# A change to a kernel

A Trainium2 kernel in Tile for eight cores. Each change is traced through the code before it is run; then its result is given, and at the end why.

## The inputs

From the reference program:

~~~python
D_MODEL = 1024
BATCH = 1
SEQ = 256
DEPTH = 2
HEAD_DIM = 64
ROT_DIM = HEAD_DIM // 4
ROPE_THETA = 500000.0
DIFF_HEADS = 4
DIFF_VDIM = 2 * HEAD_DIM
SB_HEADS = 8
MOBA_HEADS = 8
MOBA_BLOCK = 256
MOBA_TOPK = 3
MOBA_Q_CHUNK = 64
Q_BLOCK = 128
FFN_DIM = 2816
NORM_EPS = 1e-6
DIFF_QK_W = DIFF_HEADS * 2 * HEAD_DIM
DIFF_W = DIFF_HEADS * DIFF_VDIM
SB_W = SB_HEADS * HEAD_DIM
MOBA_W = MOBA_HEADS * HEAD_DIM
IN_SIZES = (DIFF_QK_W, DIFF_QK_W, DIFF_W, SB_W, SB_W, SB_W, MOBA_W, MOBA_W, MOBA_W, D_MODEL, D_MODEL, D_MODEL)
IN_W = 3 * (DIFF_QK_W + DIFF_QK_W // 2) + 3 * SB_W + 3 * MOBA_W - 3 * (DIFF_QK_W // 2) + 3 * D_MODEL - 3 * DIFF_QK_W + DIFF_QK_W * 2 + DIFF_W
kernel_name = "hybrid_diff_stickbreak_moba_macaron"
_drawn_inputs = setup_float32
def setup_float32(seed: int = 0) -> dict:
    key = jax.random.key(0)
    ks = jax.random.split(key, 24)
    f32 = jnp.float32
    def nrm(k, shape, fan_in):
        return jax.random.normal(k, shape, f32) * (fan_in ** -0.5)
    def gain(k, shape):
        return 1.0 + 0.02 * jax.random.normal(k, shape, f32)
    L, D = DEPTH, D_MODEL
    return {
        "x": jax.random.normal(ks[0], (BATCH, SEQ, D), f32),
        "w_in": nrm(ks[1], (L, D, IN_W), D),
        "w_diff_o": nrm(ks[2], (L, DIFF_W, D), DIFF_W),
        "w_sb_o": nrm(ks[3], (L, SB_W, D), SB_W),
        "w_moba_o": nrm(ks[4], (L, MOBA_W, D), MOBA_W),
        "w_out": nrm(ks[5], (L, D, D), D),
        "lam_q1": 0.1 * jax.random.normal(ks[6], (L, HEAD_DIM), f32),
        "lam_k1": 0.1 * jax.random.normal(ks[7], (L, HEAD_DIM), f32),
        "lam_q2": 0.1 * jax.random.normal(ks[8], (L, HEAD_DIM), f32),
        "lam_k2": 0.1 * jax.random.normal(ks[9], (L, HEAD_DIM), f32),
        "diff_norm_g": gain(ks[10], (L, DIFF_VDIM)),
        "ffn1_wg": nrm(ks[11], (L, D, FFN_DIM), D),
        "ffn1_wu": nrm(ks[12], (L, D, FFN_DIM), D),
        "ffn1_wd": nrm(ks[13], (L, FFN_DIM, D), FFN_DIM),
        "ffn2_wg": nrm(ks[14], (L, D, FFN_DIM), D),
        "ffn2_wu": nrm(ks[15], (L, D, FFN_DIM), D),
        "ffn2_wd": nrm(ks[16], (L, FFN_DIM, D), FFN_DIM),
        "g_ffn1_pre": gain(ks[17], (L, D)),
        "g_ffn1_post": gain(ks[18], (L, D)),
        "g_mix_pre": gain(ks[19], (L, D)),
        "g_mix_post": gain(ks[20], (L, D)),
        "g_ffn2_pre": gain(ks[21], (L, D)),
        "g_ffn2_post": gain(ks[22], (L, D)),
    }
def setup_float32(seed=0):
    import zlib
    import numpy as np
    out = dict(_drawn_inputs(seed))
    spreads = {}
    factors = {'lam_q2': 3.227,
     'diff_norm_g': 3.524,
     'g_ffn1_post': 3.798,
     'g_mix_post': 2.82,
     'g_ffn2_pre': 4.358,
     'g_ffn2_post': 18.982}
    for name, (base, spread) in spreads.items():
        noise = np.random.default_rng([zlib.crc32(name.encode()), seed]).standard_normal(out[name].shape)
        drawn = base * np.exp(spread * noise) if base else spread * noise
        out[name] = __import__('jax').numpy.asarray(drawn.astype(out[name].dtype))
    for name, factor in factors.items():
        out[name] = (out[name] * factor).astype(out[name].dtype)
    return out
def setup_inputs():
    return {k: jnp.asarray(v).astype(jnp.bfloat16) for k, v in setup_float32(0).items()}
~~~

## The kernel

This version passes the check below.

~~~python
import math
import numpy as np
import ml_dtypes
import concourse.bass as bass
import concourse.tile as tile
from concourse import mybir
BF = mybir.dt.bfloat16
F16 = mybir.dt.float16
F32 = mybir.dt.float32
AF = mybir.ActivationFunctionType
OP = mybir.AluOpType
AX = mybir.AxisListType
GROUPS = [list(range(8))]
NEG = -1e30
EPS = 1e-6
DEPTH = 3
WT_READY = {("f", 0, 1): 9.0, ("m", 0): 19.0, ("f", 0, 2): 36.0}
ALL = ("core_a", "core_b", "hbm")
def input_shard_spec():
    return {
        "ffn1_wg": (None, None, ALL),
        "ffn1_wu": (None, None, ALL),
        "ffn1_wd": (None, ALL, None),
        "ffn2_wg": (None, None, ALL),
        "ffn2_wu": (None, None, ALL),
        "ffn2_wd": (None, ALL, None),
        "w_diff_o": (None, None, ALL),
        "w_sb_o": (None, None, ALL),
        "w_moba_o": (None, None, ALL),
        "w_out": (None, ALL, None),
    }
def _tables():
    ident = np.eye(128, dtype=np.float32)
    q = np.arange(128)[:, None]
    k = np.arange(128)[None, :]
    causal = np.where(k <= q, 0.0, NEG)
    strict = np.where(q < k, 0.0, NEG)
    negtri = np.where(q >= k, -1.0, 0.0)
    stack = np.concatenate([np.eye(64), np.eye(64)], 0)
    shared = np.concatenate([ident, causal, strict, negtri, stack], 1)
    percore = np.zeros((8, 128, 64 + 128 + 16), np.float32)
    for r in range(8):
        par = r % 2
        for j in range(64):
            percore[r, 64 * par + j, j] = 1.0
        qq = (64 * par + (np.arange(128) % 64))[:, None]
        percore[r, :, 64:192] = np.where(np.arange(128)[None, :] <= qq, 0.0, NEG)
        for j in range(16):
            percore[r, 16 * r + j, 192 + j] = 1.0
    inv = 500000.0 ** (-np.arange(0, 16, 2, dtype=np.float32) / np.float32(16))
    ang = np.arange(256, dtype=np.float32)[:, None] * inv[None, :].astype(np.float32)
    cos, sin = np.cos(ang), np.sin(ang)
    c = np.ones((256, 8, 2, 8), np.float32)
    s = np.zeros((256, 8, 2, 8), np.float32)
    for h in (0, 1, 2, 3, 4, 6):
        c[:, h, 0], c[:, h, 1] = cos, cos
        s[:, h, 0], s[:, h, 1] = -sin, sin
    rope = np.stack([c, s], 1).reshape(2, 128, 256).transpose(1, 0, 2).reshape(128, 512)
    bf = ml_dtypes.bfloat16
    return shared.astype(bf), percore.astype(bf), np.ascontiguousarray(rope, dtype=np.float32)
def kernel(tc, ins, outs):
    nc = tc.nc
    out = outs[0]
    pid = nc.sync.partition_id()
    shared_np, percore_np, rope_np = _tables()
    t_shared = nc.inline_tensor(shared_np, name="tab_shared")
    t_core = nc.inline_tensor(percore_np, name="tab_core")
    t_rope = nc.inline_tensor(rope_np, name="tab_rope")
    with (
        tc.tile_pool(name="const", bufs=1) as cp,
        tc.tile_pool(name="w", bufs=1) as wp,
        tc.tile_pool(name="act", bufs=1) as ap,
        tc.tile_pool(name="ew", bufs=2) as ep,
        tc.tile_pool(name="small", bufs=1) as sp,
        tc.psum_pool(name="big", bufs=5) as pb,
        tc.psum_pool(name="red", bufs=2) as pr,
        tc.psum_pool(name="dmy", bufs=1) as pd,
        nc.allow_non_contiguous_dma(reason="column slices of replicated weights"),
    ):
        xin = []
        for hf in range(2):
            xt = cp.tile([128, 1024], BF, name=f"xin{hf}")
            nc.sync.dma_start(out=xt[:], in_=ins["x"][0, 128 * hf:128 * hf + 128, :])
            xin.append(xt)
        core = cp.tile([128, 208], BF, name="core")
        nc.sync.dma_start(out=core[:], in_=t_core[bass.ds(pid, 1), :, :].rearrange("o p f -> p (o f)"))
        shared = cp.tile([128, 576], BF, name="shared")
        nc.scalar.dma_start(out=shared[:], in_=t_shared[:, :])
        gn = {}
        for nm in ("g_ffn1_pre", "g_ffn1_post", "g_mix_pre", "g_mix_post", "g_ffn2_pre", "g_ffn2_post"):
            g = cp.tile([128, 2, 8], BF, name=nm)
            nc.scalar.dma_start(out=g[:], in_=ins[nm][:, :].rearrange("l (p k) -> p l k", k=8))
            gn[nm] = g
        chain = []
        def wload(dst, src):
            i = nc.sync.dma_start(out=dst, in_=src)
            if len(chain) >= DEPTH:
                tc.add_manual_dep(i.ins, chain[-DEPTH].ins.name,
                                  mybir.DependencyInfo(mybir.DependencyClass.Sync, mybir.DependencyReason.DATA), reason="pace weight loads")
            chain.append(i)
        def load_ffn(l, f):
            wg = wp.tile([128, 8, 352], BF, name=f"wg{l}{f}")
            wu = wp.tile([128, 8, 352], BF, name=f"wu{l}{f}")
            wd = wp.tile([128, 3, 1024], BF, name=f"wd{l}{f}")
            for t, nm in ((wg, "wg"), (wu, "wu")):
                src = ins[f"ffn{f}_{nm}"][l].rearrange("(p k) c -> p k c", k=8)
                for k0 in (0, 2, 4, 6):
                    wload(t[:, k0:k0 + 2, :], src[:, k0:k0 + 2, :])
            src = ins[f"ffn{f}_wd"][l]
            for j in range(2):
                wload(wd[:, j, :], src[128 * j:128 * j + 128, :])
            wload(wd[0:96, 2, :], src[256:352, :])
            return wg, wu, wd
        def load_mix(l):
            win = wp.tile([128, 8, 1152], BF, name=f"win{l}")
            src = ins["w_in"][l].rearrange("(p k) c -> p k c", k=8)
            hpar = pid // 2
            def piece(dst, sec, off, n):
                for c in range(0, n, 64):
                    wload(win[:, :, dst + c:dst + c + 64], src[:, :, bass.ds(off + sec + c, 64)])
            piece(0, 0, hpar * 128, 128)
            piece(128, 512, hpar * 128, 128)
            piece(256, 3072, pid * 64, 64)
            piece(320, 1536, pid * 64, 64)
            piece(384, 3584, pid * 64, 64)
            piece(448, 2048, pid * 64, 64)
            piece(512, 1024, hpar * 128, 128)
            piece(640, 2560, pid * 64, 64)
            piece(704, 4096, pid * 64, 64)
            for j in range(3):
                piece(768 + 128 * j, 4608 + 1024 * j, pid * 128, 128)
            wo = wp.tile([128, 4, 128], BF, name=f"wo{l}")
            wload(wo[:], ins["w_diff_o"][l].rearrange("(h p) c -> p h c", p=128))
            wo2 = wp.tile([128, 2, 8, 128], BF, name=f"wo2{l}")
            nc.gpsimd.memset(wo2[64:128, 0], 0.0)
            nc.gpsimd.memset(wo2[0:64, 1], 0.0)
            wload(wo2[0:64, 0], ins["w_sb_o"][l].rearrange("(h p) c -> p h c", p=64))
            wload(wo2[64:128, 1], ins["w_moba_o"][l].rearrange("(h p) c -> p h c", p=64))
            wout = wp.tile([128, 1024], BF, name=f"wout{l}")
            wload(wout[:], ins["w_out"][l])
            return win, (wo, wo2), wout
        W = {}
        W["f", 0, 1] = load_ffn(0, 1)
        rope = cp.tile([128, 2, 2, 8, 2, 8], F32, name="rope")
        nc.sync.dma_start(out=rope[:].rearrange("p h c a b d -> p (h c a b d)"), in_=t_rope[:, :])
        lam4 = cp.tile([128, 2, 4, 64], BF, name="lam4")
        for i, nm in enumerate(("lam_q1", "lam_k1", "lam_q2", "lam_k2")):
            nc.sync.dma_start(out=lam4[:, :, i, :], in_=ins[nm][:, :].partition_broadcast(128))
        gd_raw = cp.tile([128, 2], BF, name="gd_raw")
        nc.sync.dma_start(out=gd_raw[:], in_=ins["diff_norm_g"][:, :].rearrange("l p -> p l"))
        W["m", 0] = load_mix(0)
        W["f", 0, 2] = load_ffn(0, 2)
        W["f", 1, 1] = load_ffn(1, 1)
        W["m", 1] = load_mix(1)
        W["f", 1, 2] = load_ffn(1, 2)
        ident = shared[:, 0:128]
        causal = shared[:, 128:256]
        strict = shared[:, 256:384]
        negtri = shared[:, 384:512]
        stackI = shared[:, 512:576]
        sel = core[:, 0:64]
        maskd = core[:, 64:192]
        selown = core[:, 192:208]
        onesD = cp.tile([128, 128], BF, name="onesD")
        nc.vector.memset(onesD[:], 1.0 / 1024)
        ones128 = cp.tile([128, 128], BF, name="ones128")
        nc.vector.memset(ones128[:], 1.0 / 128)
        negones = cp.tile([128, 128], BF, name="negones")
        nc.vector.memset(negones[:], -1.0)
        epsc = cp.tile([128, 1], F32, name="epsc")
        nc.vector.memset(epsc[:], EPS)
        warm = cp.tile([128, 2], F32, name="warm")
        nc.vector.memset(warm[:], 1.0)
        nc.scalar.preload_act_table_set("natural_log_exp_and_others")
        nc.scalar.activation(warm[:, 0:1], warm[:, 1:2], AF.Ln)
        coef = []
        gdiff = []
        for l in range(2):
            li = 0.8 - 0.6 * math.exp(-0.3 * l)
            pr_ = sp.tile([128, 2, 64], F32, name="lamp")
            nc.vector.tensor_mul(pr_[:], lam4[:, l, 0:4:2, :], lam4[:, l, 1:4:2, :])
            ls = sp.tile([128, 2], F32, name="lams")
            nc.vector.tensor_reduce(ls[:], pr_[:], AX.X, OP.add)
            le = sp.tile([128, 2], F32, name="lame")
            nc.scalar.activation(le[:], ls[:], AF.Exp)
            cf = cp.tile([128, 1], F32, name=f"coef{l}")
            lamt = sp.tile([128, 1], F32, name="lamt")
            nc.vector.tensor_sub(lamt[:], le[:, 0:1], le[:, 1:2])
            nc.vector.tensor_scalar(cf[:], lamt[:], li, -1.0, OP.add, OP.mult)
            nc.vector.memset(cf[0:64, :], 1.0)
            coef.append(cf)
            gd = cp.tile([128, 1], F32, name=f"gd{l}")
            nc.vector.tensor_scalar(gd[:], gd_raw[:, l:l + 1], 1.0 - li, None, OP.mult)
            gdiff.append(gd)
        gpost = {}
        for nm in ("g_ffn1_post", "g_mix_post", "g_ffn2_post"):
            g = cp.tile([128, 2, 8], F32, name=nm + "s")
            nc.vector.tensor_scalar(g[:], gn[nm][:], 1.0 if nm == "g_mix_post" else 0.5, None, OP.mult)
            gpost[nm] = g
        xres = [cp.tile([128, 8, 16], F32, name=f"xres{hf}") for hf in range(2)]
        def bcast_g(gtile, l, n):
            return gtile[:, l, :].unsqueeze(2).to_broadcast([128, 8, n])
        def sigm(e):
            nc.vector.tensor_scalar(e, e, 1e18, None, OP.min)
            nc.scalar.activation(e, e, AF.Ln, bias=1.0)
            nc.scalar.activation(e, e, AF.Exp, scale=-1.0)
        def rsqrt(dst, src, scale=1.0):
            nc.scalar.activation(dst[:], src, AF.Ln, bias=epsc[:, 0:1], scale=scale)
            nc.scalar.activation(dst[:], dst[:], AF.Exp, scale=-0.5)
        def send(hf, dst, src, kind, pattern, sizes=None):
            with tc.collective(replica_groups=GROUPS, shared_outs=[dst], sems=1, stream=f"h{hf}") as cc:
                (r,) = cc.sems
                inc = cc.remote_dma_broadcast_einops(dst, src, remote_sem=r, sizes=sizes, **{kind: pattern})
                cc.wait_inc(r, inc, acquire=[dst])
        def first_norm(hf):
            xt = xin[hf]
            junk = ap.tile([128, 1024], BF, name="junk")
            ss = sp.tile([128, 1], F32, name="ss0")
            nc.scalar.activation(junk[:], xt[:], AF.Square, accum_out=ss[:])
            rs = sp.tile([128, 1], F32, name="rs0")
            rsqrt(rs, ss[:], 1.0 / 1024)
            xs = ap.tile([128, 1024], BF, name="xs0")
            nc.vector.tensor_scalar(xs[:], xt[:], rs[:, 0:1], None, OP.mult)
            xsv = xs[:].rearrange("t (p k) -> t k p", k=8)
            xtv = xt[:].rearrange("t (p k) -> t k p", k=8)
            xn = ap.tile([128, 8, 16, 8], BF, name=f"xn{hf}")
            for b in range(2):
                pt = pb.tile([128, 4, 128], F32, name="big")
                for k in range(4):
                    nc.tensor.matmul(pt[:, k, :], xsv[:, 4 * b + k, :], ident, start=True, stop=True)
                o = xn[:, :, :, 4 * b:4 * b + 4].rearrange("p r t k -> p k r t")
                gb = gn["g_ffn1_pre"][:, 0, 4 * b:4 * b + 4]
                if b == 0:
                    nc.vector.tensor_tensor(o.rearrange("p k r t -> p k r t"), pt[:].rearrange("p k (r t) -> p k r t", t=16),
                                            gb.unsqueeze(2).unsqueeze(3).to_broadcast([128, 4, 8, 16]), OP.mult)
                else:
                    for k in range(4):
                        gk = ep.tile([128, 1], F32, name="gk")
                        nc.vector.tensor_copy(gk[:], gn["g_ffn1_pre"][:, 0, 4 + k:5 + k])
                        nc.scalar.activation(xn[:, :, :, 4 + k], pt[:, k, :].rearrange("p (r t) -> p r t", t=16), AF.Copy, scale=gk[:, 0:1])
            po = pr.tile([128, 512], F32, name="red")[:, 0:128].rearrange("p (k t) -> p k t", t=16)
            for k in range(8):
                nc.tensor.matmul(po[:, k, :], xtv[:, k, :], selown, start=True, stop=True)
            nc.vector.tensor_copy(xres[hf][:], po)
            return xn
        def reduce_norm(hf, st, gpost_n, l, nxt):
            yr = st["yr"]
            T = yield (st["t"] + 2.9, 0.53)
            red = pr.tile([128, 512], F32, name="red")
            po = red[:, 0:128].rearrange("p (k t) -> p k t", t=16)
            for r in range(8):
                nc.tensor.matmul(red[:, 0:128], ident, yr[:, r].rearrange("p k t -> p (k t)"), start=r == 0, stop=r == 7)
            sq = sp.tile([128, 8, 16], BF, name=f"sq{hf}")
            nc.scalar.activation(sq[:], po, AF.Square)
            t1 = sp.tile([128, 8, 16], F32, name=f"t1{hf}")
            nc.vector.tensor_tensor(t1[:], po, bcast_g(gpost[gpost_n], l, 16), OP.mult)
            T = yield (T + 0.53 + 0.5, 0.2)
            for k in range(8):
                nc.tensor.matmul(red[:, 128:144], onesD[:], sq[:, k, :], start=k == 0, stop=k == 7)
            r1 = sp.tile([128, 16], F32, name=f"r1{hf}")
            rsqrt(r1, red[:, 128:144])
            t2 = sp.tile([128, 8, 16], F32, name=f"t2{hf}")
            nc.vector.tensor_tensor(t2[:], t1[:], r1[:].unsqueeze(1).to_broadcast([128, 8, 16]), OP.mult)
            xf = sp.tile([128, 16, 8], BF, name=f"xo{hf}")
            xfv = xf[:].rearrange("p t k -> p k t")
            if nxt is None:
                nc.vector.tensor_add(xfv, xres[hf][:], t2[:])
                st["t"] = T + 0.2 + 1.4 + 2.0
            else:
                nc.vector.tensor_add(xres[hf][:], xres[hf][:], t2[:])
                sq2 = sp.tile([128, 8, 16], BF, name=f"sq2{hf}")
                nc.scalar.activation(sq2[:], xres[hf][:], AF.Square)
                xg = sp.tile([128, 8, 16], F32, name=f"xg{hf}")
                nc.vector.tensor_tensor(xg[:], xres[hf][:], bcast_g(gn[nxt[0]], nxt[1], 16), OP.mult)
                T = yield (T + 0.2 + 1.9, 0.2)
                for k in range(8):
                    nc.tensor.matmul(red[:, 144:160], onesD[:], sq2[:, k, :], start=k == 0, stop=k == 7)
                r2 = sp.tile([128, 16], F32, name=f"r2{hf}")
                rsqrt(r2, red[:, 144:160])
                nc.vector.tensor_tensor(xfv, xg[:], r2[:].unsqueeze(1).to_broadcast([128, 8, 16]), OP.mult)
                st["t"] = T + 0.2 + 1.0 + 2.0
            xn = ap.tile([128, 8, 16, 8], BF, name=f"xn{hf}")
            send(hf, xn[:], xf[:], "repeat", "R p t k -> S p R t k")
            st["xn"] = xn
        def y_part(pys, j, n, lhs, rhs):
            for b in range(2):
                for k in range(4):
                    nc.tensor.matmul(pys[b][:, k, :], lhs(4 * b + k), rhs, start=j == 0 and k == 0, stop=j == n - 1 and k == 3, skip_group_check=True)
        def y_send(hf, st, pys, T):
            ys = ap.tile([128, 8, 8, 16], BF, name=f"ys{hf}")
            for b in range(2):
                o = ys[:, :, 4 * b:4 * b + 4, :].rearrange("p r k t -> p k r t")
                i = pys[b][:].rearrange("p k (r t) -> p k r t", t=16)
                if b == 0:
                    nc.scalar.copy(o[:], i[:])
                else:
                    nc.vector.tensor_copy(o[:], i[:])
            yr = ap.tile([128, 8, 8, 16], BF, name=f"yr{hf}")
            send(hf, yr[:], ys[:], "rearrange", "R p S k t -> S p R k t")
            st["yr"] = yr
            st["t"] = T
        def ffn(hf, st, l, f):
            wg, wu, wd = W["f", l, f]
            xn = st["xn"]
            hts, ends = [], []
            for j in range(3):
                T = yield (max(st["t"], WT_READY.get(("f", l, f), 0)), 1.06)
                ends.append(T + 1.06)
                m = 128 if j < 2 else 96
                gu = pb.tile([128, 4, 128], F32, name="big")
                for i, w in enumerate((wg, wu)):
                    for k in range(8):
                        nc.tensor.matmul(gu[0:m, i, :], w[:, k, 128 * j:128 * j + m], xn[:, :, :, k].rearrange("p r t -> p (r t)"), start=k == 0, stop=k == 7)
                e = ep.tile([128, 128], F32, name=f"e{hf}")
                nc.scalar.activation(e[0:m, :], gu[0:m, 0, :], AF.Exp, scale=-1.0)
                t = ep.tile([128, 128], F32, name=f"sg{hf}")
                u = ep.tile([128, 128], F32, name=f"u{hf}")
                sigm(e[0:m, :])
                nc.vector.tensor_copy(u[0:m, :], gu[0:m, 1, :])
                nc.vector.tensor_tensor(t[0:m, :], gu[0:m, 0, :], u[0:m, :], OP.mult)
                h = ap.tile([128, 128], BF, name=f"h{hf}{j}")
                nc.vector.tensor_tensor(h[0:m, :], t[0:m, :], e[0:m, :], OP.mult)
                hts.append(h[0:m, :])
            pys = []
            for j in range(3):
                T = yield (ends[j] + 1.7, 0.53)
                if j == 0:
                    pys = [pb.tile([128, 4, 128], F32, name="big") for b in range(2)]
                y_part(pys, j, 3, lambda k: wd[0:128 if j < 2 else 96, j, k::8], hts[j])
            y_send(hf, st, pys, T + 0.53)
        mixst = {}
        qd = [cp.tile([128, 128], BF, name=f"qd{i}") for i in range(2)]
        qm = [cp.tile([128, 128], BF, name=f"qm{i}") for i in range(2)]
        qs = [cp.tile([128, 128], BF, name=f"qs{i}") for i in range(2)]
        for i in range(2):
            nc.gpsimd.memset(qd[i][:], 0.0)
            nc.gpsimd.memset(qm[i][:], 0.0)
            nc.gpsimd.memset(qs[i][:], 0.0)
        def mixer(hf, st, l):
            win, (wo, wo2), wout = W["m", l]
            xn = st["xn"]
            if hf == 0:
                KT = ap.tile([128, 2, 2, 128], BF, name="KT")
                V = ap.tile([128, 2, 256], BF, name="V")
                mixst[l] = (KT, V)
            KT, V = mixst[l]
            nk = hf + 1
            wr = WT_READY.get(("m", l), 0)
            T = yield (max(st["t"], wr), 2.1)
            pq = pb.tile([128, 512], F32, name="big")
            for k in range(8):
                nc.tensor.matmul(pq[:], xn[:, :, :, k].rearrange("p r t -> p (r t)"), win[:, k, 0:512], start=k == 0, stop=k == 7)
            Tq = T + 2.1
            yield (wr + 3, 1.05)
            pv = pb.tile([128, 512], F32, name="big")
            for k in range(8):
                nc.tensor.matmul(pv[:, 0:256], xn[:, :, :, k].rearrange("p r t -> p (r t)"), win[:, k, 512:768], start=k == 0, stop=k == 7)
            qk = ap.tile([128, 8, 64], BF, name=f"qk{hf}")
            pq8 = pq[:].rearrange("p (h d) -> p h d", d=64)
            nc.scalar.copy(qk[:, :, 16:64], pq8[:, :, 16:64])
            ra = sp.tile([128, 8, 16], F32, name=f"ra{hf}")
            rb = sp.tile([128, 8, 16], F32, name=f"rb{hf}")
            C = rope[:, hf, 0].rearrange("p h b d -> p h (b d)")
            S = rope[:, hf, 1].rearrange("p h b d -> p h (b d)")
            nc.vector.tensor_tensor(ra[:], pq8[:, :, 0:16], C, OP.mult)
            nc.vector.tensor_tensor(rb[:, :, 0:8], pq8[:, :, 8:16], S[:, :, 0:8], OP.mult)
            nc.vector.tensor_tensor(rb[:, :, 8:16], pq8[:, :, 0:8], S[:, :, 8:16], OP.mult)
            nc.vector.tensor_tensor(qk[:, :, 0:16], ra[:], rb[:], OP.add)
            nc.scalar.copy(V[:, hf, :], pv[:, 0:256])
            T = yield (Tq + 1.2, 0.25)
            if hf == 0:
                mixst["qk", l] = True
            pt = pb.tile([128, 4, 128], F32, name="big")
            qkf = qk[:].rearrange("p h d -> p (h d)")
            nc.tensor.matmul(pt[:, 0, 0:64], qkf[:, 0:128], sel, start=True, stop=True)
            for i in (1, 2, 3):
                nc.tensor.matmul(pt[:, i, :], qkf[:, 128 * i:128 * i + 128], ident, start=True, stop=True)
            qdt, qmt, qst = qd[hf], qm[hf], qs[hf]
            nc.vector.tensor_copy(KT[:, :, hf, :], pt[:, 1:4:2, :])
            nc.scalar.mul(qdt[0:64, 0:64], pt[0:64, 0, 0:64], 0.125)
            nc.scalar.mul(qdt[64:128, 64:128], pt[64:128, 0, 0:64], 0.125)
            nc.scalar.mul(qmt[0:64, :], pt[0:64, 2, :], 0.125)
            nc.vector.tensor_scalar(qst[64:128, :], pt[64:128, 2, :], 0.125, None, OP.mult)
            while ("qk", l) not in mixst:
                yield (T + 2, 0.0)
            T = yield (T + 0.25 + 0.6, 0.3 * nk)
            pS = pb.tile([128, 2, 256], F32, name="big")
            for i, (q, mk) in enumerate(((qdt, maskd), (qmt, causal))):
                nc.tensor.matmul(pS[:, i, 0:128 * nk], q[:], KT[:, i, 0:nk, :], start=True, stop=False)
                nc.tensor.matmul(pS[:, i, 128 * hf:128 * hf + 128], ident, mk, start=False, stop=True)
            pz = pb.tile([128, 2, 128], F32, name="big")
            for kb in range(nk):
                nc.tensor.matmul(pz[:, kb, :], KT[:, 1, kb, :], qst[:], start=kb == 0, stop=False, skip_group_check=True)
            nc.tensor.matmul(pz[:, hf, :], ident, strict, start=False, stop=True, skip_group_check=True)
            Ts = T + 0.3 * nk
            nm = sp.tile([128, 2], F32, name=f"nm{hf}")
            nc.vector.tensor_reduce(nm[:], pS[:, :, 0:128 * nk], AX.X, OP.max, negate=True)
            zc = ap.tile([128, 2, 128], F32, name=f"zc{hf}")
            nc.vector.tensor_scalar(zc[:, 0:nk], pz[:, 0:nk], 40.0, None, OP.min)
            P = ap.tile([128, 2, 256], BF, name=f"P{hf}")
            sm = sp.tile([128, 2], F32, name=f"sm{hf}")
            for i in range(2):
                nc.scalar.activation(P[:, i, 0:128 * nk], pS[:, i, 0:128 * nk], AF.Exp, bias=nm[:, i:i + 1], accum_out=sm[:, i:i + 1])
            nc.scalar.activation(zc[:, 0:nk], zc[:, 0:nk], AF.Exp)
            ln = ap.tile([128, 2, 128], F32, name=f"ln{hf}")
            nc.scalar.activation(ln[:, 0:nk], zc[:, 0:nk], AF.Ln, bias=1.0)
            rc = sp.tile([128, 2], F32, name=f"rc{hf}")
            nc.vector.reciprocal(rc[:], sm[:])
            cd = ap.tile([128, 64], BF, name=f"cd{hf}")
            nc.vector.tensor_scalar(cd[:], stackI, rc[:, 0:1], coef[l][:, 0:1], OP.mult, OP.mult)
            cm = ap.tile([128, 128], BF, name=f"cm{hf}")
            nc.vector.tensor_scalar(cm[:], ident, rc[:, 1:2], None, OP.mult)
            spl = ap.tile([128, 2, 128], F16, name=f"spl{hf}")
            nc.vector.scalar_tensor_tensor(spl[:, 0:nk], pz[:, 0:nk], 60000.0, ln[:, 0:nk], OP.min, OP.max)
            yield (wr + 7, 1.6)
            pg = pb.tile([128, 3, 128], F32, name="big")
            for j in range(3):
                for k in range(8):
                    nc.tensor.matmul(pg[:, j, :], win[:, k, 768 + 128 * j:896 + 128 * j], xn[:, :, :, k].rearrange("p r t -> p (r t)"), start=k == 0, stop=k == 7)
            ge = ep.tile([128, 3, 128], F32, name=f"ge{hf}")
            nc.scalar.activation(ge[:], pg[:], AF.Exp, scale=-1.0)
            sigm(ge[:])
            gs = ge
            T = yield (Ts + 2.0, 0.2 * nk)
            pW = pb.tile([128, 2, 192], F32, name="big")
            for kb in range(nk):
                nc.tensor.matmul(pW[:, kb, 0:64], P[:, 0, 128 * kb:128 * kb + 128], cd[:], start=True, stop=True)
                nc.tensor.matmul(pW[:, kb, 64:192], P[:, 1, 128 * kb:128 * kb + 128], cm[:], start=True, stop=True)
            WT = ap.tile([128, 2, 192], BF, name=f"WT{hf}")
            nc.vector.tensor_copy(WT[:, 0:nk], pW[:, 0:nk])
            T = yield (Ts + 2.2, 0.1 * nk)
            for kb in range(nk):
                for kk in range(kb, nk):
                    nc.tensor.matmul(pz[:, kb, :], negtri if kk == kb else negones[:], spl[:, kk, :],
                                     start=False, stop=kb == nk - 1 and kk == nk - 1, skip_group_check=True)
            ws = ap.tile([128, 2, 128], BF, name=f"ws{hf}")
            nc.scalar.activation(ws[:, 0:nk], pz[:, 0:nk], AF.Exp)
            T = yield (T + 0.8, 0.2 * nk)
            pO = pb.tile([128, 320], F32, name="big")
            for kb in range(nk):
                nc.tensor.matmul(pO[:, 0:64], V[:, kb, 0:128], WT[:, kb, 0:64], start=kb == 0, stop=kb == nk - 1)
            for kb in range(nk):
                nc.tensor.matmul(pO[:, 192:320], V[:, kb, 128:256], WT[:, kb, 64:192], start=kb == 0, stop=kb == nk - 1)
            for kb in range(nk):
                nc.tensor.matmul(pO[:, 64:192], V[:, kb, 128:256], ws[:, kb, :], start=kb == 0, stop=kb == nk - 1)
            sq = sp.tile([128, 64], BF, name=f"sqd{hf}")
            nc.scalar.activation(sq[:], pO[:, 0:64], AF.Square)
            T = yield (T + 0.2 * nk + 0.5, 0.04)
            sd = pr.tile([128, 512], F32, name="red")
            nc.tensor.matmul(sd[:, 0:64], ones128[:], sq[:], start=True, stop=True)
            rd = sp.tile([128, 64], F32, name=f"rd{hf}")
            rsqrt(rd, sd[:, 0:64])
            ot = sp.tile([128, 192], BF, name=f"oa{hf}")
            nc.vector.scalar_tensor_tensor(ot[:, 0:64], pO[:, 0:64], gdiff[l][:, 0:1], rd[:], OP.mult, OP.mult)
            nc.vector.tensor_copy(ot[64:128, 64:192], pO[64:128, 192:320])
            nc.scalar.copy(ot[0:64, 64:192], pO[0:64, 64:192])
            OA = ap.tile([128, 8, 192], BF, name=f"OA{hf}")
            send(hf, OA[:], ot[:], "repeat", "R p q -> S p R q")
            T = yield (max(T + 1.0 + 2.4, wr + 10), 1.32)
            pp = pb.tile([128, 3, 128], F32, name="big")
            for h in range(4):
                nc.tensor.matmul(pp[:, 0, :], wo[:, h, :], OA[:, 2 * h:2 * h + 2, 0:64], start=h == 0, stop=h == 3)
            for j in (1, 2):
                for h in range(8):
                    nc.tensor.matmul(pp[:, j, :], wo2[:, j - 1, h, :], OA[:, h, 64:192], start=h == 0, stop=h == 7)
            m3 = ap.tile([128, 3, 128], F32, name=f"m3{hf}")
            nc.vector.tensor_tensor(m3[:], pp[:], gs[:], OP.mult)
            ma = ap.tile([128, 128], F32, name=f"ma{hf}")
            nc.vector.tensor_add(ma[:], m3[:, 0], m3[:, 1])
            mb = ap.tile([128, 128], BF, name=f"mb{hf}")
            nc.vector.tensor_add(mb[:], ma[:], m3[:, 2])
            T = yield (T + 1.32 + 1.4, 0.53)
            pys = [pb.tile([128, 4, 128], F32, name="big") for b in range(2)]
            y_part(pys, 0, 1, lambda k: wout[:, k::8], mb[:])
            y_send(hf, st, pys, T + 0.53)
        def network(hf):
            st = {"t": 5.0 + hf, "xn": first_norm(hf)}
            for l in range(2):
                yield from ffn(hf, st, l, 1)
                yield from reduce_norm(hf, st, "g_ffn1_post", l, ("g_mix_pre", l))
                yield from mixer(hf, st, l)
                yield from reduce_norm(hf, st, "g_mix_post", l, ("g_ffn2_pre", l))
                yield from ffn(hf, st, l, 2)
                yield from reduce_norm(hf, st, "g_ffn2_post", l, ("g_ffn1_pre", 1) if l == 0 else None)
            yield (st["t"], 0.53)
            output(hf, st["xn"])
        def output(hf, xn):
            ot = ap.tile([128, 128, 8], BF, name=f"ot{hf}")
            for b in range(2):
                pf = pb.tile([128, 4, 128], F32, name="big")
                for k in range(4):
                    nc.tensor.matmul(pf[:, k, :], xn[:, :, :, 4 * b + k].rearrange("p r t -> p (r t)"), ident, start=True, stop=True)
                o = ot[:, :, 4 * b:4 * b + 4].rearrange("t p k -> t k p")
                if b == 0:
                    nc.scalar.copy(o, pf[:])
                else:
                    nc.vector.tensor_copy(o, pf[:])
            nc.sync.dma_start(out=out[0, 128 * hf:128 * hf + 128, :], in_=ot[:].rearrange("t p k -> t (p k)"))
        def drive(gens):
            clock = 0.0
            want = {i: next(g) for i, g in enumerate(gens)}
            while want:
                i = min(want, key=lambda i: (max(want[i][0], clock), want[i][1], i))
                ready, cost = want[i]
                start = max(ready, clock)
                try:
                    nxt = gens[i].send(start)
                    want[i] = nxt
                except StopIteration:
                    del want[i]
                clock = start + cost
        with tc.manual_schedule(engines={mybir.EngineType.PE, mybir.EngineType.Pool}):
            drive([network(0), network(1)])
~~~

## The check

Each version is built for the chip and then run in the instruction-level simulator with its race detector on. The run must end, and the outputs must be finite and agree with the reference within bounds. A version can fail by a data race, a semaphore race, a deadlock, NaN or inf, wrong values, a read of memory that it has not written, or a refusal by the build. The simulator fills memory that was never written with NaN and refuses most reads of bytes that still belong to an earlier tile. Tile gives a tile its slot at its first write; tiles of one tag take their slots in the order in which the code first writes them, while other ready work may be reordered; a deadlock over slots is found when the kernel is built.

## Change 1, to the kernel above

~~~diff
--- before.py
+++ after.py
@@ -197,6 +197,9 @@
             g = cp.tile([128, 2, 8], F32, name=nm + "s")
             nc.vector.tensor_scalar(g[:], gn[nm][:], 1.0 if nm == "g_mix_post" else 0.5, None, OP.mult)
             gpost[nm] = g
+        XN = [cp.tile([128, 8, 16, 8], BF, name=f"xn{hf}") for hf in range(2)]
+        YR = [cp.tile([128, 8, 8, 16], BF, name=f"yr{hf}") for hf in range(2)]
+        OAS = [cp.tile([128, 8, 192], BF, name=f"OA{hf}") for hf in range(2)]
         xres = [cp.tile([128, 8, 16], F32, name=f"xres{hf}") for hf in range(2)]
         def bcast_g(gtile, l, n):
             return gtile[:, l, :].unsqueeze(2).to_broadcast([128, 8, n])
@@ -207,11 +210,11 @@
         def rsqrt(dst, src, scale=1.0):
             nc.scalar.activation(dst[:], src, AF.Ln, bias=epsc[:, 0:1], scale=scale)
             nc.scalar.activation(dst[:], dst[:], AF.Exp, scale=-0.5)
-        def send(hf, dst, src, kind, pattern, sizes=None):
-            with tc.collective(replica_groups=GROUPS, shared_outs=[dst], sems=1, stream=f"h{hf}") as cc:
-                (r,) = cc.sems
-                inc = cc.remote_dma_broadcast_einops(dst, src, remote_sem=r, sizes=sizes, **{kind: pattern})
-                cc.wait_inc(r, inc, acquire=[dst])
+        free_sems = []
+        def send(dst, src, kind, pattern):
+            r = free_sems.pop(0)
+            inc = cc.remote_dma_broadcast_einops(dst, src, remote_sem=r, **{kind: pattern})
+            cc.wait_inc(r, inc, acquire=[dst])
         def first_norm(hf):
             xt = xin[hf]
             junk = ap.tile([128, 1024], BF, name="junk")
@@ -223,7 +226,7 @@
             nc.vector.tensor_scalar(xs[:], xt[:], rs[:, 0:1], None, OP.mult)
             xsv = xs[:].rearrange("t (p k) -> t k p", k=8)
             xtv = xt[:].rearrange("t (p k) -> t k p", k=8)
-            xn = ap.tile([128, 8, 16, 8], BF, name=f"xn{hf}")
+            xn = XN[hf]
             for b in range(2):
                 pt = pb.tile([128, 4, 128], F32, name="big")
                 for k in range(4):
@@ -279,14 +282,14 @@
                 rsqrt(r2, red[:, 144:160])
                 nc.vector.tensor_tensor(xfv, xg[:], r2[:].unsqueeze(1).to_broadcast([128, 8, 16]), OP.mult)
                 st["t"] = T + 0.2 + 1.0 + 2.0
-            xn = ap.tile([128, 8, 16, 8], BF, name=f"xn{hf}")
-            send(hf, xn[:], xf[:], "repeat", "R p t k -> S p R t k")
+            xn = XN[hf]
+            send(xn[:], xf[:], "repeat", "R p t k -> S p R t k")
             st["xn"] = xn
         def y_part(pys, j, n, lhs, rhs):
             for b in range(2):
                 for k in range(4):
                     nc.tensor.matmul(pys[b][:, k, :], lhs(4 * b + k), rhs, start=j == 0 and k == 0, stop=j == n - 1 and k == 3, skip_group_check=True)
-        def y_send(hf, st, pys, T):
+        def y_send(st, pys, T):
             ys = ap.tile([128, 8, 8, 16], BF, name=f"ys{hf}")
             for b in range(2):
                 o = ys[:, :, 4 * b:4 * b + 4, :].rearrange("p r k t -> p k r t")
@@ -295,8 +298,8 @@
                     nc.scalar.copy(o[:], i[:])
                 else:
                     nc.vector.tensor_copy(o[:], i[:])
-            yr = ap.tile([128, 8, 8, 16], BF, name=f"yr{hf}")
-            send(hf, yr[:], ys[:], "rearrange", "R p S k t -> S p R k t")
+            yr = YR[hf]
+            send(yr[:], ys[:], "rearrange", "R p S k t -> S p R k t")
             st["yr"] = yr
             st["t"] = T
         def ffn(hf, st, l, f):
@@ -327,7 +330,7 @@
                 if j == 0:
                     pys = [pb.tile([128, 4, 128], F32, name="big") for b in range(2)]
                 y_part(pys, j, 3, lambda k: wd[0:128 if j < 2 else 96, j, k::8], hts[j])
-            y_send(hf, st, pys, T + 0.53)
+            y_send(st, pys, T + 0.53)
         mixst = {}
         qd = [cp.tile([128, 128], BF, name=f"qd{i}") for i in range(2)]
         qm = [cp.tile([128, 128], BF, name=f"qm{i}") for i in range(2)]
@@ -454,8 +457,8 @@
             nc.vector.scalar_tensor_tensor(ot[:, 0:64], pO[:, 0:64], gdiff[l][:, 0:1], rd[:], OP.mult, OP.mult)
             nc.vector.tensor_copy(ot[64:128, 64:192], pO[64:128, 192:320])
             nc.scalar.copy(ot[0:64, 64:192], pO[0:64, 64:192])
-            OA = ap.tile([128, 8, 192], BF, name=f"OA{hf}")
-            send(hf, OA[:], ot[:], "repeat", "R p q -> S p R q")
+            OA = OAS[hf]
+            send(OA[:], ot[:], "repeat", "R p q -> S p R q")
             T = yield (max(T + 1.0 + 2.4, wr + 10), 1.32)
             pp = pb.tile([128, 3, 128], F32, name="big")
             for h in range(4):
@@ -472,7 +475,7 @@
             T = yield (T + 1.32 + 1.4, 0.53)
             pys = [pb.tile([128, 4, 128], F32, name="big") for b in range(2)]
             y_part(pys, 0, 1, lambda k: wout[:, k::8], mb[:])
-            y_send(hf, st, pys, T + 0.53)
+            y_send(st, pys, T + 0.53)
         def network(hf):
             st = {"t": 5.0 + hf, "xn": first_norm(hf)}
             for l in range(2):
@@ -510,4 +513,6 @@
                     del want[i]
                 clock = start + cost
         with tc.manual_schedule(engines={mybir.EngineType.PE, mybir.EngineType.Pool}):
-            drive([network(0), network(1)])
+            with tc.collective(replica_groups=GROUPS, shared_outs=[t[:] for t in XN + YR + OAS], sems=28) as cc:
+                free_sems.extend(cc.sems)
+                drive([network(0), network(1)])
~~~

### Trace

1. The diff in order.
   - New `XN`, `YR`, `OAS`: two tiles each in pool `cp`, replacing fresh `ap` tiles of the same names.
   - `send` drops `hf` and `sizes`, takes a semaphore with `free_sems.pop(0)`, and uses an outer `cc`. The per-send `tc.collective` and its `stream` are gone.
   - `first_norm` and `reduce_norm` use `XN[hf]`.
   - `y_send` loses its `hf` parameter, and its receive buffer is `YR[hf]`. Both callers are changed to match.
   - `mixer` uses `OAS[hf]`.
   - One `tc.collective` with `sems=28` and six shared tiles encloses `drive`.

2. Space. Per partition, `XN` takes 2 × 2048 bytes, `YR` 2 × 2048 and `OAS` 2 × 3072. The same names with the same shapes left `ap`, which has `bufs=1`, so the sum does not grow.

3. Are 28 semaphores enough? Per half and layer there are three `reduce_norm` sends, three `y_send` sends (two `ffn`, one `mixer`) and one `OA` send, which is 7. Two layers give 14 and two halves give 28. The last `pop(0)` takes the last entry. Each semaphore serves one send, so no wait can be met by the increment of another send. This closes.

4. Are `cc` and `free_sems` bound when used? `send` is a closure in `kernel`. `cc` is assigned by the last `with`, before `drive` starts the generators, and `free_sems.extend(cc.sems)` runs before `drive`. Both names resolve.

5. With the per-send collective removed, what keeps a peer from writing a receive buffer still being read? For `XN[hf]`: a peer sends new `xf` only after its `yr` wait, which counts `ys` from all eight cores. Each core's `ys` for that half comes after its matmuls on `xn`; in `mixer`, `pq`, `pv` and `pg` all feed `mb` through `OA` or the gates. So the next write to `XN[hf]` follows every core's reads.
   - `first_norm` writes `XN[hf]` locally, and the first remote write to it needs that core's own `ys`. This is ordered too.
   - For `OAS[hf]`: the next layer's `OA` send comes after a `yr` round whose `ys` used the old `OA`. Ordered.
   - For `YR[hf]`: the next `ys` of that half needs `xn` from all cores, and each `xf` comes after the eight `ident` matmuls on `yr`. Ordered, provided that each half has its own `YR`. The argument runs along one half's chain only.

6. Does each half have its own `YR`? The new header is `def y_send(st, pys, T):` and its body still says `name=f"ys{hf}"` and `yr = YR[hf]`. `hf` is neither a parameter nor assigned there, so Python takes it from the enclosing function `kernel`. The first loop there is `for hf in range(2):` over `xin`, which leaves `hf` at 1. The list comprehensions for `XN`, `YR` and `xres` have a scope of their own and do not change it. No NameError follows: every call of `y_send`, from either half, sees 1. Half 0 thus uses tile `ys1` and `YR[1]`, and so does half 1. `YR[0]` is never written by a send.

7. Trace of `drive` for the first round. Both halves become ready at `WT_READY` 9.0.
   - Half 0 runs its three gate groups from 9.0 to 12.18, and its first `y_part` from 12.18 to 12.71.
   - Half 1 runs a gate group to 13.77. Half 0 finishes its `y_part` calls at 14.83 and calls `y_send`, with its reduction ready at 17.73.
   - Half 1 runs gate groups to 16.95, then `y_part` at 16.95 and 17.59, ending at 18.12. Its last `y_part` is ready at 18.65.
   - Half 0 resumes at 18.12 and emits the eight matmuls that read `yr[:, r]`, now in `YR[1]`. Its next step is ready at 19.15.
   - Half 1 resumes at 18.65, finishes `y_part`, and calls `y_send` into the same `YR[1]`.

8. So on one core the program order is: half 0 sends into `YR[1]`, waits, reads `YR[1]`, then half 1 sends. Does anything order a peer's half 1 broadcast after this core's half 0 reads? The peer's half 1 `ys` depends on its own half 1 hidden tiles, its weights, and its TensorE order. That order puts the peer's half 0 reduction ahead, which shows only that all cores have sent their half 0 `ys`, not that this core has read them. The first signal in half 0's chain telling the peer that this core has read `yr` is the half 0 `xn` exchange, which half 1's send does not wait for. The removed per-send `tc.collective` over `dst` was the other place for such a handshake, and the single outer one is entered once.

9. Could the shared tile `ys1` supply the order? With `bufs=1`, the second `ys1` waits for the local send that reads the first one. That concerns the sender's own source buffer; it says nothing of a remote core's matmuls reading the destination. Local dependencies on `YR[1]` order this core's instructions only; the remote write comes from another core's DMA. The Trainium skill's overview says that engines run in parallel and synchronise only through semaphores, and no semaphore joins these two accesses.

10. Remaining places. The operands of matmul, copy and broadcast keep shape and dtype. `XN[hf]` in `reduce_norm` and `OAS[hf]` in `mixer` use real parameters, so they pick the right half.

11. Forecast. The certain fault is that both halves share `YR[1]`: peers' half 1 broadcast writes bytes that the half 0 reduction matmuls may still be reading, with no ordering across cores on any schedule. The race detector should meet it in the first round, before outputs are compared. Mixed values in the reduction would be the second symptom.

Verdict before the run: it fails with a data race (chance of passing: 4 in 100).

### Result

The version failed with a data race.

~~~text
concourse.bass_interp.WorkerRaceCondition: Worker process crashed during simulation: 1 (exit code 1), 2 (exit code 1), 3 (exit code 1), 4 (exit code 1), 5 (exit code 1), 6 (exit code 1), 7 (exit code 1), 8 (exit code 1)
Worker 1 raised bass_rust.RaceCondition: Multi-core race on yr1_308: prior op issued by core 0, current op issued by core 5 (detected on core 0)
WRITE(yr1_308) without proper synchronization with prior op READ(yr1_308) which is core 0 PE instruction #348, but this WRITE is only synchronized with core 0 PE instructions through #240.
Prior Instruction I-635 :  PE Matmult out=[dt.float32@red_629_set:[[512, 128], [1, 128]]] in=[dt.bfloat16@yr1_308_set+640:[[1024, 128], [1, 128]], dt.bfloat16@shared_126_set:[[576, 128], [1, 128]]] start_tensor_calc=False stop_tensor_calc=False tile_size=(128, 128) tile_position=(0, 0) ldweights=False  layer=timed_kernel
Current Instruction I-653 :  PL RemoteDMABroadcastHostgenTriggerAnt wait:S[Activation_88]>=38 out=[dt.bfloat16@yr1_308_set:[[1024, 128], [1, 1024]]] in=[dt.bfloat16@ys1_650_set:[[1024, 128], [1, 1024]]] contiguous_bytes=256 remote_sem=102 remote_sem_name=collective_1_88 local_sem_update=SyncUpdate(sync_type='semaphore', id=143, ant_name='DMAHOSTGEN2_88', update_mode='sem-add-imm', update_value=16, update_reg=None) src_stride_d=256 src_stride_i=262144 src_stride_j=0 dst_stride_s=256 dst_stride_i=262144 dst_stride_j=0 dim_i=128 dim_j=1 dst_shared=False cce=0 cce_dtype=0 replica_group_size=8 port [cut]
Prior Instruction Traceback:
File "kernel.py", line 518, in kernel
drive([network(0), network(1)])
File "kernel.py", line 510, in drive
nxt = gens[i].send(start)
File "kernel.py", line 483, in network
yield from reduce_norm(hf, st, "g_ffn1_post", l, ("g_mix_pre", l))
File "kernel.py", line 255, in reduce_norm
nc.tensor.matmul(red[:, 0:128], ident, yr[:, r].rearrange("p k t -> p (k t)"), start=r == 0, stop=r == 7)
~~~

## Trying a fix

Step 6 found this fault: `def y_send(st, pys, T):` reads `hf` from `kernel`, where it is 1, so both halves receive in `YR[1]`. The message's `yr1_308`, read by core 0 PE instruction #348 and written from core 5 out of `ys1_650`, is that tile. The repair has to give `y_send` its half again, in both callers.

~~~diff
--- before.py
+++ after.py
@@ -290,5 +290,5 @@
                 for k in range(4):
                     nc.tensor.matmul(pys[b][:, k, :], lhs(4 * b + k), rhs, start=j == 0 and k == 0, stop=j == n - 1 and k == 3, skip_group_check=True)
-        def y_send(st, pys, T):
+        def y_send(hf, st, pys, T):
             ys = ap.tile([128, 8, 8, 16], BF, name=f"ys{hf}")
             for b in range(2):
@@ -331,5 +331,5 @@
                     pys = [pb.tile([128, 4, 128], F32, name="big") for b in range(2)]
                 y_part(pys, j, 3, lambda k: wd[0:128 if j < 2 else 96, j, k::8], hts[j])
-            y_send(st, pys, T + 0.53)
+            y_send(hf, st, pys, T + 0.53)
         mixst = {}
         qd = [cp.tile([128, 128], BF, name=f"qd{i}") for i in range(2)]
@@ -476,5 +476,5 @@
             pys = [pb.tile([128, 4, 128], F32, name="big") for b in range(2)]
             y_part(pys, 0, 1, lambda k: wout[:, k::8], mb[:])
-            y_send(st, pys, T + 0.53)
+            y_send(hf, st, pys, T + 0.53)
         def network(hf):
             st = {"t": 5.0 + hf, "xn": first_norm(hf)}
~~~

With its own half, each `y_send` uses `YR[hf]` and `ys{hf}`, and a new `ys` of a half follows the `xn` round that every core sends after its reduction matmuls. The count stays at 28 semaphores and the space total keeps step 2's balance, since `ys0` only returns. The remaining risk is a second fault hidden by the first, in the single collective's entry or in the reuse of `XN` and `OAS`; the chain per half argues against the latter. Chance of passing: 85 in 100.

The patched version passed the check.

The run confirms that restoring `hf` in `y_send` and its two calls clears the race, and that the single collective with 28 semaphores passes beside it; the patched version was not run on a chip. The patch cures the fault and gives up nothing but the shortened signature. The three hunks belong together, and no run tested one alone. The code shows no other place with this slip.

## Why change 1 failed

The rule, which comes from the message, is that a remote write into a buffer needs order with the receiver's reads of it. `cc.wait_inc` with `acquire=[dst]` delays this core's later accesses; by itself it tells a peer nothing. Before the change `y_send` had its own `hf`, and `yr{hf}` kept the two chains in separate tiles.

A chip can be harmed: a late core would sum half 1's bytes into half 0 (not run). The Trainium skill's overview calls unsynchronised access to the same memory a real hazard.

The trace in hindsight. The forecast was right. Step 6 decided it by resolving `hf` to `kernel`'s leftover 1, and step 8 showed that no signal that half 1's send waits for tells a peer of this core's read; both hold. Recounted: 28 sends, and the clocks of step 7 (12.18, 14.83, 17.73, 18.12, 18.65, 19.15) hold. Step 8's remark that the removed `tc.collective` could carry a handshake is a guess about unprinted behaviour, but the verdict does not need it: the patched version passes with the single outer collective kept. That pass also bears out step 5, whose order along one half's chain holds once each half has its own `YR`. No second fault showed.

To carry over. When a parameter is dropped from a nested function, find every remaining use of that name in its body and what the enclosing scope last bound it to; where it picks a remote receive buffer, check that two independent send chains do not land in one tile.
